# A change to a kernel

A Trainium2 kernel in raw Bass. Each change is traced through the code before it is run; then its result is given, and at the end why.

## The inputs

From the reference program:

~~~python
D_MODEL = 1024
BATCH = 1
SEQ = 512
DEPTH = 1
N_MEM = 256
A_HEADS = 4
A_HEAD_DIM = 64
A_V_DIM = 2 * A_HEAD_DIM
B_GROUPS = ((128, 1), (512, 4), (2048, 16))
B_HEADS_PER_GROUP = 4
B_HEAD_DIM = 128
C_HEADS = 4
C_HEAD_DIM = 128
N_BRANCHES = 3
BRANCH_WIDTH = 512
D_FF = -(-8 * D_MODEL // (3 * 256)) * 256
Q_BLOCK = 128
EPS = 1e-6
ALIBI_MAX_BIAS = 8.0
A_QK_COLS = A_HEADS * 2 * A_HEAD_DIM
A_V_COLS = A_HEADS * A_V_DIM
B_COLS = len(B_GROUPS) * B_HEADS_PER_GROUP * B_HEAD_DIM
C_Q_COLS = C_HEADS * C_HEAD_DIM
IN_SIZES = (A_QK_COLS, A_QK_COLS, A_V_COLS, B_COLS, B_COLS, B_COLS, C_Q_COLS)
D_IN = sum(IN_SIZES)
DEPTH_2 = 2
CHUNK = 64
D_MIX = D_MODEL
D_A = D_MIX // 2
D_B = D_MIX - D_A
HGRN_KDIM = 128
HGRN_HEADS = D_A // HGRN_KDIM
HGRN_VDIM = D_A // HGRN_HEADS
POOL_WINDOWS = (2, 4, 8, 16)
POOL_GROUPS = len(POOL_WINDOWS)
POOL_CH = D_B // POOL_GROUPS
D_IN_2 = 4 * D_A + D_B
D_FF_2 = ((8 * D_MODEL // 3) + 127) // 128 * 128
XA_HEADS = 4
def setup_inputs(seed=0):
    out = dict(first_inputs(seed))
    for name, value in second_inputs(seed + 1).items():
        if name != "x":
            out[name + "_2"] = value
    return out
def setup_inputs(seed=0):
    import zlib
    import numpy as np
    out = dict(_drawn_inputs(seed))
    spreads = {}
    factors = {'b_gate': 8.0,
     'a_q_norm': 4.396,
     'a_k_norm': 4.758,
     'a_lambda_k1': 8.0,
     'a_lambda_q2': 8.0,
     'a_subln': 4.902,
     'b_q_norm': 8.0,
     'b_k_norm': 8.0,
     'mem_norm': 8.0,
     'c_q_norm': 8.0,
     'c_k_norm': 8.0,
     'norm_ffn': 2.847,
     'xa_norm_2': 5.387,
     'mem_norm_2': 3.686,
     'ffn2_norm_2': 4.833}
    for name, (base, spread) in spreads.items():
        noise = np.random.default_rng([zlib.crc32(name.encode()), seed]).standard_normal(out[name].shape)
        drawn = base * np.exp(spread * noise) if base else spread * noise
        out[name] = __import__('jax').numpy.asarray(drawn.astype(out[name].dtype))
    for name, factor in factors.items():
        out[name] = (out[name] * factor).astype(out[name].dtype)
    return out
~~~

## The kernel

This version passes the check below. Parts that the changes do not touch are left out, as marked.

~~~python
import math
from contextlib import ExitStack
import numpy as np
import concourse.bass as bass
from concourse import mybir
P = 128
F32 = mybir.dt.float32
F32R = mybir.dt.float32r
U8 = mybir.dt.uint8
ACT = mybir.ActivationFunctionType
ALU = mybir.AluOpType
AX = mybir.AxisListType
T = 512
NT = T // P
D = 1024
DC = D // P
NM = 256
NF = 2816 // P
EPS = 1e-6
NHEAD = 4
# ... lines 21 to 26 stand in the diff
KB = 1024
def column_plan():
    plan, at = {}, 0
# ... lines 30 to 40 left out
class Schedule:
    def __init__(self):
        self.steps = []
        self.units = []
        self.njobs = 0
# ... lines 46 to 52 stand in the diff
        if kind in ("refresh", "memfresh", "hsq"):
            a["sq"] = self.nsq % SQS
            a["sq_free"] = self.sq_reader.get(a["sq"])
            self.nsq += 1
            self.sq_reader[a["sq"]] = (("hsum", a["id"]) if kind == "hsq" else
                                       ("xs" if kind == "refresh" else "ms", (a["n"], a["m"])))
        if kind in ("refresh", "memfresh") and a["m"] == 0:
# ... lines 60 to 69 stand in the diff
    def job(self, tile0, nk, /, **a):
        j = self.njobs
        self.njobs += 1
        self.step("job", j=j, tile0=tile0, nk=nk, **a)
        norms, self.norms = self.norms, []
        for kind, n in norms:
            self.step(kind, n=n)
        self.step("evac", j=j, tile0=tile0, nk=nk, **a)
        self.flush()
        return j
    def column(self, name, l, column, /, **a):
        t0 = len(self.units) * UT
        self.unit(name, l, [(k, column) for k in range(DC)])
        return self.job(t0, DC, **a)
# ... lines 84 to 89 left out
def spread(work, slots):
    state = [0, 0]
    def fill():
        state[1] += 1
        upto = len(work) * min(state[1], slots) // slots
        while state[0] < upto:
            state[0] += 1
            work[state[0] - 1]()
    return fill
def build_schedule():
    s = Schedule()
    step, column = s.step, s.column
    step("setup")
# ... lines 103 to 108 stand in the diff
        s.defer(lambda: step("hnorm", id=id, src=src, gain=gain, ones=ones, n=n, dim=dim, sq=sq))
    def vturn(**a):
        s.defer(lambda: step("vturn", **a))
    needx = {k: [("xl", (0, k))] for k in range(DC)}
    for h in range(NHEAD):
        for w, (c, g) in enumerate((("Q", "a_q_norm"), ("K", "a_k_norm"))):
            j = column("w_in", 0, 4 * w + h, rhs="x", n=T, evac="scale", dst=("A" + c, h), need=needx)
            needx = {}
            hnorm(("A" + c, h), ("A" + c, h), g, "halves", T, 64, [("evac", j)])
        j = column("w_in", 0, 8 + h, rhs="x", n=T, evac="scale", dst=("VT", h % 2), free=[("v", ("A", h - 2))] if h >= 2 else [])
        vturn(id=("A", h), src=("VT", h % 2), nt=NT, dst=("AV", h), need=("evac", j))
# ... lines 120 to 148 stand in the diff
                for m in (2 * jj, 2 * jj + 1):
                    gate_chunk(n, m, gate_dst(m))
# ... lines 151 to 156 left out
    def b_jobs(h):
        out = []
        for g in range(3):
            for w, (c, gain) in enumerate((("Q", "b_q_norm"), ("K", "b_k_norm"))):
                def go(g=g, w=w, c=c, gain=gain):
                    dst = (f"B{c}{h % 2}", g)
                    free = [("score", b_tiles[h - 2][-1]["i"])] if h >= 2 else []
# ... lines 164 to 171 left out
                      dfree=[("pv", b_tiles[h - 2][-1]["i"])] if h >= 2 else [])
            out.append(go)
        return out
    b_tiles = [[dict(kind="B", h=h, t=t, need=[("hn", (f"B{c}{g}", h)) for c in "QK" for g in range(3)],
                     need_v=[("v", ("B", h, g)) for g in range(3)]) for t in range(NT)] for h in range(NHEAD)]
    a_tiles = [dict(kind="A", h=h, t=t, need=[("hn", ("AQ", h)), ("hn", ("AK", h))], need_v=[("v", ("A", h))])
               for h in range(NHEAD) for t in range(NT)]
# ... lines 179 to 214 left out
        vturn(id=("C", h), src=("VT", h % 2), nt=NM // P, dst=("CV", h), need=("evac", j))
    gates_c = [lambda m=m: gate_chunk(2, m, ("GC", m)) for m in range(DC)]
    gates_c[0]()
    attend([dict(kind="C", h=h, t=t, need=[("hn", ("CQ", h)), ("hn", ("CK", h))], need_v=[("v", ("C", h))])
            for h in range(NHEAD) for t in range(NT)], gates_c[1:])
# ... lines 220 to 223 left out
        need = {k: [("ylo", k)] for k in range(DC)} if m == 0 else {}
# ... lines 225 to 241 left out
    for l in range(LAYERS):
# ... lines 243 to 245 left out
        needx = {k: [("xl", (norm, k))] for k in range(DC)}
# ... lines 247 to 298 left out
        rest = heads_out(0)
        first, second = memory(1 + l, 1, f"mem_norm_2_{l}"), []
        rest[0]()
        rest[1]()
        jk = []
# ... lines 304 to 322 left out
        rest = heads_out(1)
# ... lines 324 to 335 left out
        s.norms.append(("rstd", norm))
        needx, jq = {k: [("xl", (norm, k))] for k in range(DC)}, {}
        queries = []
# ... lines 339 to 353 stand in the diff
            j = column("xa_wo_2", l, m, rhs="xo", n=T, evac="resid", m=m, c=1.0, need=need)
            step("refresh", n=norm, m=m, gain=f"ffn2_norm_2_{l}", need=("evac", j))
# ... lines 356 to 375 left out
RAISES = {
# ... lines 377 to 379 left out
    "dve": ["setup", "xs", "xl", "rstd", "ms", "ml", "rstdm", "evac", "x", "hrec", "hn", "max", "nmax", "pn", "pvd",
            "olo", "y", "ylo", "fg", "fu", "fm", "fhh", "fhl", "fin", "hprep", "qkt", "lvd", "ho", "hgated",
# ... lines 382 to 393 stand in the diff
        def sig(name, key=None):
            counts.mark(name, key)
            last[engine_of[name]] = (sems[name], counts.now[name])
            return sems[name], 1
        def on(name, key=None):
            return sems[name], counts.value(name, key)
# ... lines 400 to 403 left out
        def fixed(name, shape, dt=F32):
            size = int(np.prod(shape[1:])) * (1 if dt == U8 else 4)
            t = nc.alloc_sbuf_tensor_at(name, shape, dt, offset=top[0])
            top[0] += (size + 31) // 32 * 32
            return t
# ... lines 409 to 411 left out
        X = fixed("x_res", [P, DC, T])
        xh_at = top[0]
        XH = fixed("x_hi", [P, DC, T], F32R)
        XL = fixed("x_lo", [P, DC, T], F32R)
# ... lines 416 to 419 left out
        cols = fixed("cols", [P, NCOL])
        ones = fixed("ones", [P, P])
        halves = fixed("halves", [P, P])
# ... lines 423 to 429 stand in the diff
            assert arena + kb * KB + size <= nc.sbuf_usable_end, (name, kb, size, nc.sbuf_usable_end - arena)
            return nc.alloc_sbuf_tensor_at(name, shape, dt, offset=arena + int(kb * KB))
        masks_f = area("masks_f", 0, [P, 7, P])
        AQ, AK, AV = (area(n, o, [P, NHEAD, T]) for n, o in (("a_q", 0), ("a_k", 8), ("a_v", 16)))
        AO = area("a_out", 42, [P, NHEAD, T])
        OAH, OAL = (area(n, o, [P, NHEAD, T], F32R) for n, o in (("oa_hi", 0), ("oa_lo", 8)))
        BQ = [area(f"b_q{s}", o, [P, 3, T]) for s, o in ((0, 24), (1, 0))]
# ... lines 437 to 443 stand in the diff
        OCH, OCL = (area(n, o, [P, NHEAD, T], F32R) for n, o in (("oc_hi", 0), ("oc_lo", 8)))
        GC = area("gate_c", 54, [P, DC, T])
        MRAW = area("mem_raw", 16, [P, DC, NM])
# ... lines 447 to 449 left out
        ML2 = nc.alloc_sbuf_tensor_at("mem2_lo", [P, DC, NM], F32R, offset=xh_at + 8 * KB)
        def mem_tensors(n, m):
            if n == 0:
# ... lines 453 to 458 stand in the diff
        VT = area("vt_sb", 94, [P, 2, T])
        GT = area("gate_sb", 98, [P, 2, T])
# ... lines 461 to 464 left out
        HK = area("h_k", 8, [P, 2, T])
        HS = area("h_suf", 12, [P, 2, T])
        QT, KT = (area(n, o, [P, 2, T]) for n, o in (("h_qt", 16), ("h_kt", 20)))
# ... lines 468 to 479 left out
        XQ = area("x_q", 8, [P, DC, T])
        XK = area("x_k", 0, [P, DC, NM])
        XV = area("x_v", 24, [P, DC, NM])
        XOH, XOL = (area(n, o, [P, DC, T], F32R) for n, o in (("xo_hi", 32), ("xo_lo", 48)))
# ... lines 484 to 497 left out
        LAM = small[:, 4:5]
        def lb(l, m):
            return small[:, 28 + 8 * l + m:29 + 8 * l + m]
# ... lines 501 to 507 stand in the diff
        TR = flat[:, 2 * T:4 * T]
        O = PS[:, 7, :]
        def bank(j):
            return PS[:, 4 + j % 3, :]
        def job_done(a):
# ... lines 513 to 518 stand in the diff
        block = ctx.enter_context(nc.Block())
        @block.sync
        def _(sp):
            sp.dma_start(X[:, :, :], dram["x"]).then_inc(sems["d_x"], 16)
            step = RAW * RING
            def load(i, c):
                if not (isinstance(i, int) and i * step + c < RAW):
                    sp.wait_ge(sems["unit_ready"], i * step + (c - RAW + 1))
                src = dram["weights"][bass.ds(i * step + c, 1)].rearrange("a p n -> (a p) n")
                sp.dma_start(raw[c % RAW][:, :], src).then_inc(raw_landed[c % RAW], 16)
# ... lines 529 to 539 left out
            sp.wait_ge(sems["d_out"], 16 * DC)
# ... lines 541 to 565 left out
            for c in range(NU % step):
                split(NU // step, c, c + 1 < NU % step)
# ... lines 568 to 576 stand in the diff
                return pe.matmul(out, lo, xhi, start=False, stop=stop)
            def norm_sum(kind, norm):
# ... lines 579 to 581 left out
                wait_free("O")
# ... lines 583 to 585 left out
            for kind, a in SCHEDULE.steps:
                if kind == "setup":
                    pe.wait_ge(sems["d_consts"], 96)
# ... lines 589 to 594 left out
                elif kind == "job":
# ... lines 596 to 600 left out
                    for k in range(a["nk"]):
# ... lines 602 to 611 left out
                        mm = three(out, hi, lo, xhi[:, k, 0:n], xlo[:, k, 0:n], k == 0, k == a["nk"] - 1)
                        if c == UT - 1:
                            mm.then_inc(*sig("unit_free", tile // UT))
                        elif k == a["nk"] - 1:
                            mm.then_inc(*sig("job_mid", a["j"]))
                elif kind == "hnorm":
                    pe.wait_ge(*on("hsq", a["id"]))
                    wait_free("O")
                    lhs = halves if a["ones"] == "halves" else ones
                    pe.matmul(O[:, 0:a["n"]], lhs[:, :], SQ[:, a["sq"], 0:a["n"]], start=True, stop=True)\
                        .then_inc(*sig("hsum", a["id"]))
# ... lines 623 to 667 stand in the diff
                    for key in a["need_v"]:
                        pe.wait_ge(*on(*key))
                    wait_free("O")
                    if what == "A":
                        for c in range(NT):
                            mm = pe.matmul(O, AV[:, h, c * P:(c + 1) * P], PT[:, c, :], start=(c == 0), stop=(c == NT - 1))
                    elif what == "B":
                        v = BV[h % 2]
                        pe.matmul(O, v[:, 0, 0:P], PT[:, 0, :], start=True, stop=False)
                        for g in (1, 2):
                            for c in range(NT):
                                tt = slice(c * P, (c + 1) * P)
                                pe.matmul(O[:, tt], v[:, g, tt], PT[:, 3 + g, tt], start=False, stop=False,
                                          skip_group_check=True)
                        for c in range(1, NT):
                            mm = pe.matmul(O, v[:, 0, c * P:(c + 1) * P], PT[:, c, :], start=False, stop=(c == NT - 1))
                    elif what == "C":
                        for c in range(2):
                            mm = pe.matmul(O, CV[:, h, c * P:(c + 1) * P], PT[:, c, :], start=(c == 0), stop=(c == 1))
                    else:
# ... lines 688 to 705 stand in the diff
                                c = 2 * jj + w
                                pe.wait_ge(sems["unit_ready"], i * 4 + (u0 + c + 1))
                                if not isinstance(i, int):
                                    pe.wait_ge(sems[name], i * 2 + (first + jj - 1))
                                for k in range(DC):
# ... lines 711 to 714 left out
                                    mm = three(PS[:, c, :], whi[r][:, cc], wlo[r][:, cc], XH[:, k, :], XL[:, k, :],
                                               k == 0, k == DC - 1)
                                mm.then_inc(sems["unit_free"], 1)
                                if isinstance(i, int) and jj == 0 and w == 0:
                                    norm_sum("rstd", n)
                    gate_up(0)
                    with pe.Fori(1, NF // 2) as i:
# ... lines 722 to 733 stand in the diff
                        if 1 <= li <= 7:
                            size = 1 << (li - 1)
                            for c in range(NT):
                                def second(ap):
                                    return ap.rearrange("p (b two h) -> p b two h", two=2, h=size)[:, :, 1, :]
                                mm = pe.matmul(second(out[:, o + c * P:o + (c + 1) * P]), k[:, hh, c * P:(c + 1) * P],
# ... lines 740 to 747 left out
                        for sc, t0, t1, at in pairs:
                            w = (t1 - t0) * P
# ... lines 750 to 756 stand in the diff
                    pe.wait_ge(*on("v", (l, 2 * pr + hh)))
                    wait_free("O")
# ... lines 759 to 764 left out
                    for t, group in enumerate(terms):
                        for x, (sc, w) in enumerate(group):
                            mm = pe.matmul(O[:, t * P:(t + 1) * P], v[:, sc * P:(sc + 1) * P], w, start=(x == 0),
                                           stop=(x == len(group) - 1))
                    mm.then_inc(*sig("ho_mm", (l, 2 * pr + hh)))
# ... lines 770 to 773 left out
                    pe.wait_ge(sems["d_poolw"], 16 * (l + 1))
# ... lines 775 to 778 left out
        def _(act):
            def copy(out, in_, scale=1.0):
                return act.activation(out, in_, ACT.Copy, scale=scale)
# ... lines 782 to 785 left out
            for kind, a in SCHEDULE.steps:
# ... lines 787 to 789 left out
                        act.dma_start(t[tuple([slice(None)] * len(t.shape))], dram[name]).then_inc(sems["d_consts"], 16)
# ... lines 791 to 797 left out
                        act.wait_ge(sems["d_x"], 16)
                        act.wait_ge(sems["d_consts"], 96)
# ... lines 800 to 814 left out
                                .then_inc(sems["d_mem"], 16)
                elif kind == "memfresh":
                    n, m = a["n"], a["m"]
                    act.wait_ge(sems["d_mem"], 16 * (2 * n + 1))
# ... lines 819 to 832 left out
                elif kind == "hnorm":
# ... lines 834 to 837 left out
                    act.activation(sd[:, 0:a["n"]], O[:, 0:a["n"]], ACT.Sqrt, bias=EPS,
                                   scale=1.0 / a["dim"]).then_inc(*sig("hsd", a["id"]))
                    sd_reader[0] = a["id"]
                elif kind == "vturn":
                    act.wait_ge(*on("vt", a["id"]))
                    for key in a.get("dfree", []):
                        act.wait_ge(*on(*key))
                    copy(buf(a["dst"]), TR[:, 0:a["nt"] * P]).then_inc(*sig("v", a["id"]))
                elif kind == "gate":
                    act.wait_ge(*on(*a["need"]))
# ... lines 848 to 873 stand in the diff
                    i, t, nk = a["i"], a["t"], kinds[a["kind"]]
                    act.wait_ge(*on("turned", i))
                    if t == 0 and i:
                        act.wait_ge(*on("pv", i - 1))
                    copy(PT[:, 0:nk, t * P:(t + 1) * P],
                         TR[:, 0:nk * P].rearrange("p (c q) -> p c q", c=nk)).then_inc(*sig("pt", i))
                elif kind == "pv":
                    i, h, what = a["i"], a["h"], a["kind"]
                    if what == "X":
# ... lines 883 to 889 stand in the diff
                elif kind == "split":
                    for key in a["need"]:
                        act.wait_ge(*on(*key))
                    hi = (OAH if a["dst"][0] == "OA" else MIXH)[:, a["dst"][1], :]
                    copy(hi, buf(a["src"])).then_inc(*sig("ohi", a["id"]))
                elif kind == "evac" and a["evac"] == "branch" and a["b"] == 2:
                    act.wait_ge(*on("y", (2, a["m"])))
                    copy(YH[:, a["m"], :], X[:, a["m"], :]).then_inc(*sig("yhi", a["m"]))
                elif kind == "reload":
                    act.wait_ge(*on("ylo", DC - 1))
                    act.wait_ge(*own("act"))
                    act.dma_start(X[:, :, :], dram["x"]).then_inc(sems["d_reload"], 16)
# ... lines 902 to 928 left out
        def _(dve):
            def after_own():
                if "dve" in last:
                    dve.wait_ge(*own("dve"))
# ... lines 933 to 935 left out
            for kind, a in SCHEDULE.steps:
                if kind == "setup":
                    dve.wait_ge(sems["d_consts"], 96)
# ... lines 939 to 988 left out
                elif kind == "evac":
# ... lines 990 to 997 left out
                        dve.tensor_tensor(buf(a["dst"])[:, 0:a["n"]], out, r, ALU.mult).then_inc(*sig("evac", a["j"]))
                    elif a["evac"] == "resid":
                        if a["rhs"] == "y" and m == 0:
                            dve.wait_ge(sems["d_reload"], 16)
# ... lines 1002 to 1004 left out
                        dve.tensor_tensor(FG[:, :], out, X[:, m, :], ALU.add).then_inc(*sig("evac", a["j"]))
# ... lines 1006 to 1008 left out
                    else:
# ... lines 1010 to 1013 left out
                            dve.tensor_tensor(y, out, y, ALU.mult).then_inc(*sig("evac", a["j"]))
                        else:
                            g = buf(a["gate"])
                            dve.tensor_tensor(g, out, g, ALU.mult).then_inc(*sig("evac", a["j"]))
                            after_own()
                            dve.tensor_tensor(y, y, g, ALU.add).then_inc(*sig("y", (b, m)))
# ... lines 1020 to 1023 left out
                elif kind == "hnorm":
# ... lines 1025 to 1027 left out
                    dve.wait_ge(*on("hsd", a["id"]))
                    dve.reciprocal(rec[:, 0:n], sd[:, 0:n]).then_inc(*sig("hrec", a["id"]))
                    after_own()
                    dve.scalar_tensor_tensor(buf(a["src"]), buf(a["src"]), gain_of(a["gain"]), rec[:, 0:n],
# ... lines 1032 to 1041 stand in the diff
                    n = 1
# ... lines 1043 to 1071 stand in the diff
                    else:
                        dve.tensor_scalar(p, p, rs[:, 0:1], None, ALU.mult).then_inc(*sig("pn", i))
                elif kind == "pv":
                    h, what = a["h"], a["kind"]
                    after_own()
                    if what == "A":
# ... lines 1078 to 1084 stand in the diff
                                              ALU.subtract).then_inc(*sig("olo", key))
                    else:
                        hi, lo = parts["O" + what]
                        dve.wait_ge(*on("ohi", out_key(a)))
                        dve.tensor_tensor(lo[:, h, :], O, hi[:, h, :].bitcast(F32), ALU.subtract)\
                            .then_inc(*sig("olo", out_key(a)))
                elif kind == "split":
# ... lines 1092 to 1094 left out
                    dve.wait_ge(*on("ohi", a["id"]))
                    dve.tensor_tensor(lo[:, c, :], buf(a["src"]), hi[:, c, :].bitcast(F32), ALU.subtract)\
# ... lines 1097 to 1117 left out
                        dve.tensor_tensor(FU[:, :], PS[:, 2 * jj + 1, :], RSTD[:, :], ALU.mult).then_inc(sems["fu"], 1)
                        dve.wait_ge(sems["silu"], i * 2 + (silu0 + jj + 1))
                        dve.wait_ge(sems["fu"], at("fu"))
# ... lines 1121 to 1136 left out
                elif kind == "hprep":
                    l, pr = a["l"], a["pr"]
                    after_own()
                    dve.memset(HS[:, :, :], 1.0).then_inc(*sig("hprep", (l, pr, "s")))
                    for hh in range(2):
# ... lines 1142 to 1145 left out
                        dve.tensor_scalar(HF[pr][:, hh, :], HF[pr][:, hh, :], one_minus_lb(l, h), lb(l, h),
                                          ALU.mult, ALU.add).then_inc(*sig("hprep", (l, pr) if hh else (l, pr, "f")))
                elif kind == "level":
                    l, pr, li = a["l"], a["pr"], a["li"]
# ... lines 1150 to 1167 stand in the diff
                        after_own()
                        dve.tensor_tensor(s[:, :, 0, :], s[:, :, 0, :],
                                          b[:, :, 1, size - 1:size].broadcast_to([P, nb, size]), ALU.mult)\
                            .then_inc(*sig("qkt", (l, pr, "s", li)))
                        after_own()
                        dve.tensor_tensor(b[:, :, 1, :], b[:, :, 1, :],
                                          b[:, :, 0, size - 1:size].broadcast_to([P, nb, size]), ALU.mult)\
                            .then_inc(*sig("qkt", (l, pr, "p", li)))
                    src = S if li % 2 == 0 else TR
                    tiles = src.rearrange("p (c t) -> p c t", t=P)
# ... lines 1178 to 1180 left out
                    if li == 0:
                        dve.tensor_tensor(ad, tiles, ident[:, :].rearrange("p (a t) -> p a t", a=1)
                                          .broadcast_to([P, 2 * NT, P]), ALU.mult).then_inc(*sig("lvd", (l, pr, li)))
                    elif li <= 7:
# ... lines 1185 to 1188 left out
                        dve.copy_predicated(second(ad), mask, second(tiles)).then_inc(*sig("lvd", (l, pr, li)))
                    elif li == 8:
                        dve.tensor_copy(A128[:, :, :, :].rearrange("p a c t -> p a (c t)"),
                                        src.rearrange("p (a t) -> p a t", a=2)[:, :, 0:2 * P])\
                            .then_inc(*sig("lvd", (l, pr, li)))
# ... lines 1194 to 1199 stand in the diff
                    dve.wait_ge(*on("ho_mm", (a["l"], h)))
                    dve.tensor_copy(HO[a["pr"]][:, a["hh"], :], O).then_inc(*sig("ho", (a["l"], h)))
# ... lines 1202 to 1205 left out
                    dve.tensor_tensor(HO[a["pr"]][:, a["hh"], :], HO[a["pr"]][:, a["hh"], :], HG[a["pr"]][:, a["hh"], :], ALU.mult)\
# ... lines 1207 to 1232 left out
                elif kind == "final":
                    for m in range(DC):
                        after_own()
                        dve.scalar_tensor_tensor(X[:, m, :], X[:, m, :], col("final_norm_2", m), RSTD[:, :],
                                                 ALU.mult, ALU.mult).then_inc(*sig("fin", m))
# ... lines 1238 to 1243 left out
def distance_constants():
    pos = tokens_by_residue(np.arange(T))
    dist = np.abs(pos[:, None] - pos[None, :]).astype(np.float32)
# ... lines 1247 to 1253 stand in the diff
    for h in range(NHEAD):
        g0 = np.where(dist <= 64, -slopes_b[0, h] * dist, out_of).reshape(NT, P, T).transpose(1, 0, 2)
# ... lines 1256 to 1262 stand in the diff
    masks = []
    for li in range(7):
        h = 1 << li
# ... lines 1266 to 1271 left out
    bias_a, bias_b = distance_constants()
# ... lines 1273 to 1277 left out
    for u, (name, l, tiles) in enumerate(SCHEDULE.units):
# ... lines 1279 to 1307 left out
        dram = {k: nc.dram_tensor(f"in_{k}", a.shape, mybir.dt.from_np(a.dtype), kind="ExternalInput").ap()
                for k, a in arrays.items()}
# ... lines 1310 to 1316 left out
~~~

## The check

Each version is built for the chip and then run in the instruction-level simulator with its race detector on. The run must end, and the outputs must be finite and agree with the reference within bounds. A version can fail by a data race, a semaphore race, a deadlock, NaN or inf, wrong values, a read of memory that it has not written, or a refusal by the build. The simulator fills memory that was never written with NaN and refuses most reads of bytes that still belong to an earlier tile.

## Change 1, to the kernel above

~~~diff
--- before.py
+++ after.py
@@ -21,6 +21,8 @@
 UT = 8
 RAW = 3
 SQS = 2
+BIAS_SLOTS = 4
+SPS = 4
 RING = 4
 LAMBDA_INIT = 0.8 - 0.6 * math.exp(0.0)
 LAYERS = 2
@@ -46,7 +48,6 @@
         self.nsq = 0
         self.sq_reader = {}
         self.last_sum = None
-        self.nbias = 0
         self.norms = []
         self.later = []
     def step(self, kind, /, **a):
@@ -60,10 +61,6 @@
             a["ssum_free"] = self.last_sum
         if kind in ("rstd", "rstdm"):
             self.last_sum = ("sum", (kind, a["n"]))
-        if kind == "bias":
-            self.nbias += 1
-        if kind == "score":
-            a["nbias"] = self.nbias
         self.steps.append((kind, a))
     def unit(self, name, l, tiles):
         self.units.append((name, l, tiles))
@@ -103,6 +100,8 @@
     for m in range(DC):
         step("refresh", n=0, m=m, gain="norm_mix")
     s.norms.append(("rstd", 0))
+    for i in range(BIAS_SLOTS):
+        step("bias", kind="A", i=i, h=0, t=i)
     def hnorm(id, src, gain, ones, n, dim, need):
         step("hsq", id=id, src=src, n=n, need=need)
         sq = s.steps[-1][1]["sq"]
@@ -120,29 +119,41 @@
     def gate_chunk(n, m, dst, free=()):
         j = column("w_gate", 0, 8 * n + m, rhs="x", n=T, evac="scale", dst=dst, free=list(free))
         step("gate", n=n, m=m, dst=dst, need=("evac", j))
-    i = 0
+    ntiles = 0
     def attend(tiles, work, after_pv=None):
-        nonlocal i
-        fill = spread(work, 2 * len(tiles))
+        nonlocal ntiles
+        kind = tiles[0]["kind"]
+        ahead = 1 if kind in "AB" else 2
+        before = ntiles - 1
+        fill = spread(work, 2 * len(tiles) - (4 if kind == "X" else 0))
+        def turn(a):
+            step("turn", **a)
+            fill()
+            if a["t"] == NT - 1:
+                step("pv", **a)
+                if after_pv:
+                    after_pv(a["h"])
         for k, a in enumerate(tiles):
-            a["i"] = i
-            if a["t"] == 0 and a["kind"] in "AB":
-                step("bias", kind=a["kind"], h=a["h"], after=("nmax", i - 1) if i else None)
+            a["i"] = ntiles
+            if k < SPS and before >= 0:
+                a["before"] = before
+            if k >= ahead:
+                step("probs", **tiles[k - ahead])
             step("score", **a)
+            if kind in "AB":
+                bias(ntiles + BIAS_SLOTS)
             fill()
-            if k:
-                step("turn", **tiles[k - 1])
-                fill()
-                if a["t"] == 0:
-                    step("pv", **tiles[k - 1])
-                    if after_pv:
-                        after_pv(tiles[k - 1]["h"])
-            i += 1
-        fill()
-        step("turn", **tiles[-1])
-        step("pv", **tiles[-1])
-        if after_pv:
-            after_pv(tiles[-1]["h"])
+            if k >= ahead:
+                turn(tiles[k - ahead])
+            ntiles += 1
+        for a in tiles[-ahead:]:
+            step("probs", **a)
+        for a in tiles[-ahead:]:
+            turn(a)
+    def bias(i):
+        if i < 2 * NHEAD * NT:
+            kind, rest = ("A", i) if i < NHEAD * NT else ("B", i - NHEAD * NT)
+            step("bias", kind=kind, i=i, h=rest // NT, t=rest % NT)
     def branch(n, o, gate_dst, gates_done):
         for jj in range(DC // 2):
             if not gates_done:
@@ -339,15 +350,14 @@
         for c in range(DC):
             def go(c=c):
                 nonlocal needx
-                jq[c] = column("xa_wq_2", l, c, rhs="x", n=T, evac="scale", dst=("XQ", c), need=needx)
+                column("xa_wq_2", l, c, rhs="x", n=T, evac="scale", dst=("XQ", c), need=needx)
+                jq[c] = s.njobs - 1
                 needx = {}
             queries.append(go)
         for go in queries[:4]:
             go()
-        for h in range(NHEAD):
-            attend([dict(kind="X", h=h, t=t, l=l, need=[("evac", jq[2 * h + 1]), ("evac", jk[2 * h + 1])],
-                         need_v=[("v", ("X", l, 2 * h + 1))]) for t in range(NT)],
-                   {0: queries[4:6], 1: queries[6:7], 2: queries[7:8]}.get(h, []))
+        attend([dict(kind="X", h=h, t=t, l=l, need=[("evac", jk[2 * h + 1])], queries=(jq, 2 * h + 1),
+                     need_v=[("v", ("X", l, 2 * h + 1))]) for h in range(NHEAD) for t in range(NT)], queries[4:])
         norm += 1
         for m in range(DC):
             need = {k: [("olo", ("X", l, k))] for k in range(DC)} if m == 0 else {}
@@ -382,12 +392,13 @@
             "pooled", "ptmp"],
     "pool": ["unit_hi", "unit_ready"],
 }
-DMAS = ["d_x", "d_consts", "d_bias", "d_mem", "d_reload", "d_poolw", "d_out"]
+DMAS = ["d_x", "d_consts", "d_mem", "d_reload", "d_poolw", "d_out"]
 def program(nc, dram, counts):
     ctx = ExitStack()
     with ctx:
         sems = {n: ctx.enter_context(nc.semaphore(n)) for ns in RAISES.values() for n in ns}
         sems.update({n: ctx.enter_context(nc.semaphore(n)) for n in DMAS})
+        d_bias = [ctx.enter_context(nc.semaphore(f"d_bias{k}")) for k in range(BIAS_SLOTS)]
         raw_landed = [ctx.enter_context(nc.semaphore(f"raw_landed{k}")) for k in range(RAW)]
         engine_of = {n: e for e, ns in RAISES.items() for n in ns}
         last = {}
@@ -423,7 +434,7 @@
         ident = fixed("ident", [P, P])
         masks = fixed("masks", [P, 7, P], U8)
         poolrec = fixed("poolrec", [P, 4, 16])
-        small = fixed("small", [P, 64])
+        small = fixed("small", [P, 96])
         arena = top[0]
         def area(name, kb, shape, dt=F32):
             size = int(np.prod(shape[1:])) * 4
@@ -437,7 +448,7 @@
         BK = [area(f"b_k{s}", o + 6, [P, 3, T]) for s, o in ((0, 24), (1, 0))]
         BV = [area(f"b_v{s}", o + 12, [P, 3, T]) for s, o in ((0, 24), (1, 0))]
         OBH, OBL = (area(n, o, [P, NHEAD, T], F32R) for n, o in (("ob_hi", 42), ("ob_lo", 50)))
-        BIAS = area("bias", 58, [P, NT * 768])
+        BIAS = area("bias", 58, [P, BIAS_SLOTS, 768])
         CQ = area("c_q", 24, [P, NHEAD, T])
         CK = area("c_k", 32, [P, NHEAD, NM])
         CV = area("c_v", 36, [P, NHEAD, NM])
@@ -453,6 +464,7 @@
                 return MRAW[:, m, :], MH, ML
             return MRAW2[m // 4][:, m % 4, :], MH2, ML2
         SP = area("probs", 70, [P, 2, 1024])
+        SP4 = SP[:, :, :].rearrange("p a n -> p (a n)").rearrange("p (a n) -> p a n", a=SPS)
         PT = area("probs_t", 78, [P, 6, T])
         SD = area("sd", 90, [P, T])
         REC = area("rec", 92, [P, T])
@@ -501,7 +513,8 @@
         def one_minus_lb(l, m):
             return small[:, 32 + 8 * l + m:33 + 8 * l + m]
         def pair_of(first, i):
-            return small[:, first + 2 * (i % 2):first + 2 * (i % 2) + 2]
+            return small[:, first + 2 * (i % SPS):first + 2 * (i % SPS) + 2]
+        MAX, NEG_MAX, TOTAL, RECIP = 48, 56, 64, 72
         PS = ctx.enter_context(nc.psum_tensor("ps", [P, 8, T], F32))
         flat = PS[:, :, :].rearrange("p b n -> p (b n)")
         S = flat[:, 0:2 * T]
@@ -513,6 +526,10 @@
             end = a["tile0"] + a["nk"]
             return on("unit_free", end // UT - 1) if end % UT == 0 else on("job_mid", a["j"])
         jobs = [a for k, a in SCHEDULE.steps if k == "job"]
+        def probs(a):
+            return SP[:, a["i"] % 2, :] if a["kind"] in "AB" else SP4[:, a["i"] % SPS, :]
+        def score_bank(a):
+            return ((0, 1), S) if a["kind"] in "AB" else ((a["i"] % 2,), PS[:, a["i"] % 2, 0:NM])
         kinds = {"A": 4, "B": 6, "C": 2, "X": 2}
         def out_key(a):
             return ("X", a["l"], 2 * a["h"]) if a["kind"] == "X" else (a["kind"], a["h"])
@@ -568,9 +585,9 @@
         @block.tensor
         def _(pe):
             free = {}
-            def wait_free(slot):
-                if slot in free:
-                    pe.wait_ge(*on(*free[slot]))
+            def wait_free(*slots):
+                for step in {free[slot]: 1 for slot in slots if slot in free}:
+                    pe.wait_ge(*on(*step))
             def three(out, hi, lo, xhi, xlo, start, stop):
                 pe.matmul(out, hi, xhi, start=start, stop=False)
                 pe.matmul(out, hi, xlo, start=False, stop=False)
@@ -623,45 +640,52 @@
                     free["O"] = ("hsd", a["id"])
                 elif kind == "vturn":
                     pe.wait_ge(*on(*a["need"]))
-                    wait_free("T")
+                    wait_free("T0")
                     src = buf(a["src"])
                     for t in range(a["nt"]):
                         mm = pe.transpose(TR[:, t * P:(t + 1) * P], src[:, t * P:(t + 1) * P], ident[:, :])
                     mm.then_inc(*sig("vt", a["id"]))
-                    free["T"] = ("v", a["id"])
+                    free["T0"] = ("v", a["id"])
                 elif kind == "score":
                     i, h, t, what = a["i"], a["h"], a["t"], a["kind"]
                     if t == 0:
                         for key in a["need"]:
                             pe.wait_ge(*on(*key))
-                    wait_free("S")
+                        if what == "X":
+                            jq, c = a["queries"]
+                            pe.wait_ge(*on("evac", jq[c]))
+                    slots, sc = score_bank(a)
+                    wait_free(*(f"S{b}" for b in slots))
                     tt = slice(t * P, (t + 1) * P)
                     if what == "A":
                         for c in range(2):
                             r = slice(64 * c, 64 * c + 64)
-                            mm = pe.matmul(S[:, c * T:(c + 1) * T], AQ[r, h, tt], AK[r, h, :], start=True, stop=True)
+                            mm = pe.matmul(sc[:, c * T:(c + 1) * T], AQ[r, h, tt], AK[r, h, :], start=True, stop=True)
                     elif what == "B":
                         q, k = BQ[h % 2], BK[h % 2]
-                        pe.matmul(S[:, 0:T], q[:, 0, tt], k[:, 0, :], start=True, stop=True)
+                        pe.matmul(sc[:, 0:T], q[:, 0, tt], k[:, 0, :], start=True, stop=True)
                         for g in (1, 2):
                             o = T + (g - 1) * P
-                            mm = pe.matmul(S[:, o:o + P], q[:, g, tt], k[:, g, tt], start=True, stop=True)
+                            mm = pe.matmul(sc[:, o:o + P], q[:, g, tt], k[:, g, tt], start=True, stop=True)
                     elif what == "C":
-                        mm = pe.matmul(S[:, 0:NM], CQ[:, h, tt], CK[:, h, :], start=True, stop=True)
+                        mm = pe.matmul(sc, CQ[:, h, tt], CK[:, h, :], start=True, stop=True)
                     else:
                         for c in range(2):
-                            mm = pe.matmul(S[:, 0:NM], XQ[:, 2 * h + c, tt], XK[:, 2 * h + c, :],
+                            mm = pe.matmul(sc, XQ[:, 2 * h + c, tt], XK[:, 2 * h + c, :],
                                            start=(c == 0), stop=(c == 1))
                     mm.then_inc(*sig("score", i))
-                    free["S"] = ("nmax", i) if what in "AB" else ("exp", i)
+                    for b in slots:
+                        free[f"S{b}"] = ("nmax", i) if what in "AB" else ("exp", i)
                 elif kind == "turn":
                     i = a["i"]
                     pe.wait_ge(*on("pn", i))
-                    wait_free("T")
+                    wait_free("T0", "T1") if a["kind"] == "B" else wait_free("T0")
                     for c in range(kinds[a["kind"]]):
-                        mm = pe.transpose(TR[:, c * P:(c + 1) * P], SP[:, i % 2, c * P:(c + 1) * P], ident[:, :])
+                        mm = pe.transpose(TR[:, c * P:(c + 1) * P], probs(a)[:, c * P:(c + 1) * P], ident[:, :])
                     mm.then_inc(*sig("turned", i))
-                    free["T"] = ("pt", i)
+                    free["T0"] = ("pt", i)
+                    if a["kind"] == "B":
+                        free["T1"] = ("pt", i)
                 elif kind == "pv":
                     i, h, what = a["i"], a["h"], a["kind"]
                     pe.wait_ge(*on("pt", i))
@@ -688,18 +712,17 @@
                         for c in range(2):
                             mm = pe.matmul(O, XV[:, 2 * h, c * P:(c + 1) * P], PT[:, c, :], start=(c == 0), stop=(c == 1))
                         mm.then_inc(*sig("pv", (i, 0)))
-                        wait_free("T")
+                        wait_free("T1")
                         for c in range(2):
-                            mm = pe.matmul(TR[:, 0:T], XV[:, 2 * h + 1, c * P:(c + 1) * P], PT[:, c, :],
+                            mm = pe.matmul(TR[:, T:2 * T], XV[:, 2 * h + 1, c * P:(c + 1) * P], PT[:, c, :],
                                            start=(c == 0), stop=(c == 1))
-                        free["T"] = ("olo", ("X", a["l"], 2 * h + 1))
+                        free["T1"] = ("olo", ("X", a["l"], 2 * h + 1))
                     mm.then_inc(*sig("pv", i))
                     free["O"] = ("pvd", ("A", h)) if what == "A" else ("olo", out_key(a))
                 elif kind == "ffn":
                     n, u0 = a["n"], a["unit0"]
                     fg0, fu0 = counts.value("fg", ("base", n)), counts.value("fu", ("base", n))
-                    for slot in "ST":
-                        wait_free(slot)
+                    wait_free("S0", "S1", "T0", "T1")
                     def gate_up(i):
                         for jj in range(2):
                             for w, (name, first) in enumerate((("fg", fg0), ("fu", fu0))):
@@ -722,12 +745,13 @@
                         gate_up(i)
                     for u in range(2 * NF):
                         counts.mark("unit_free", u0 + u)
-                    free["S"] = free["T"] = ("fu", ("end", n))
+                    for slot in ("S0", "S1", "T0", "T1"):
+                        free[slot] = ("fu", ("end", n))
                 elif kind == "level":
                     l, pr, li = a["l"], a["pr"], a["li"]
-                    slot, out = ("S", S) if li % 2 == 0 else ("T", TR)
+                    slots, out = (("S0", "S1"), S) if li % 2 == 0 else (("T0", "T1"), TR)
                     pe.wait_ge(*on("hprep", (l, pr)) if li == 0 else on("qkt", (l, pr, li)))
-                    wait_free(slot)
+                    wait_free(*slots)
                     q, k = (HQ[pr], HK) if li == 0 else (QT, KT)
                     for hh in range(2):
                         o = hh * T
@@ -750,7 +774,8 @@
                             mm = pe.matmul(out[:, o + at * P:o + at * P + w], k[:, hh, sc * P:(sc + 1) * P],
                                            q[:, hh, t0 * P:t1 * P], start=True, stop=True)
                     mm.then_inc(*sig("lev", (l, pr, li)))
-                    free[slot] = ("lvd", (l, pr, li))
+                    for slot in slots:
+                        free[slot] = ("lvd", (l, pr, li))
                 elif kind == "hout":
                     l, pr, hh = a["l"], a["pr"], a["hh"]
                     pe.wait_ge(*on("lvd", (l, pr, 9)))
@@ -848,26 +873,26 @@
                     act.activation(buf(a["dst"]), buf(a["dst"]), ACT.Sigmoid,
                                    bias=col("b_gate", 8 * a["n"] + a["m"])).then_inc(*sig("gate", (a["n"], a["m"])))
                 elif kind == "bias":
-                    if a["after"]:
-                        act.wait_ge(*on(*a["after"]))
-                    w = NT * (T if a["kind"] == "A" else 768)
-                    act.dma_start(BIAS[:, 0:w], dram["bias" + a["kind"]][a["h"]]).then_inc(sems["d_bias"], 16)
+                    i, w = a["i"], T if a["kind"] == "A" else 768
+                    if i >= BIAS_SLOTS:
+                        act.wait_ge(*on("nmax", i - BIAS_SLOTS))
+                    act.dma_start(BIAS[:, i % BIAS_SLOTS, 0:w], dram["bias" + a["kind"]][a["h"], :, a["t"]])\
+                        .then_inc(d_bias[i % BIAS_SLOTS], 16)
                 elif kind == "score":
                     i, what = a["i"], a["kind"]
                     act.wait_ge(*on("nmax", i))
-                    nmx, tot = pair_of(48, i), pair_of(52, i)
+                    nmx, tot = pair_of(NEG_MAX, i), pair_of(TOTAL, i)
                     if what == "A":
                         for c in range(2):
-                            p = SP[:, i % 2, c * T:(c + 1) * T]
+                            p = probs(a)[:, c * T:(c + 1) * T]
                             act.activation(p, p, ACT.Exp, bias=nmx[:, c:c + 1], accum_out=tot[:, c:c + 1])\
                                 .then_inc(*sig("exp", i))
                     elif what == "B":
-                        p = SP[:, i % 2, 0:768]
+                        p = probs(a)[:, 0:768]
                         act.activation(p, p, ACT.Exp, bias=nmx[:, 0:1], accum_out=tot[:, 0:1]).then_inc(*sig("exp", i))
                     else:
-                        if i >= 2:
-                            act.wait_ge(*on("turned", i - 2))
-                        act.activation(SP[:, i % 2, 0:NM], S[:, 0:NM], ACT.Exp, bias=nmx[:, 0:1],
+                        act.wait_ge(*on("turned", a.get("before", i - SPS)))
+                        act.activation(probs(a)[:, 0:NM], score_bank(a)[1], ACT.Exp, bias=nmx[:, 0:1],
                                        scale=1.0 if what == "C" else 256 ** -0.5,
                                        accum_out=tot[:, 0:1]).then_inc(*sig("exp", i))
                 elif kind == "turn":
@@ -883,7 +908,7 @@
                         act.wait_ge(*on("pv", (i, 0)))
                         copy(XOH[:, 2 * h, :], O).then_inc(*sig("ohi", out_key(a)))
                         act.wait_ge(*on("pv", i))
-                        copy(XOH[:, 2 * h + 1, :], TR[:, 0:T]).then_inc(*sig("ohi", ("X", a["l"], 2 * h + 1)))
+                        copy(XOH[:, 2 * h + 1, :], TR[:, T:2 * T]).then_inc(*sig("ohi", ("X", a["l"], 2 * h + 1)))
                     elif what != "A":
                         act.wait_ge(*on("pv", i))
                         copy(parts["O" + what][0][:, h, :], O).then_inc(*sig("ohi", out_key(a)))
@@ -1032,10 +1057,10 @@
                                              ALU.mult, ALU.mult).then_inc(*sig("hn", a["id"]))
                 elif kind == "score":
                     i, t, what = a["i"], a["t"], a["kind"]
-                    mx, nmx = pair_of(44, i), pair_of(48, i)
-                    after_own()
-                    if t == 0 and what in "AB":
-                        dve.wait_ge(sems["d_bias"], 16 * a["nbias"])
+                    mx, nmx = pair_of(MAX, i), pair_of(NEG_MAX, i)
+                    after_own()
+                    if what in "AB":
+                        dve.wait_ge(d_bias[i % BIAS_SLOTS], 16 * (i // BIAS_SLOTS + 1))
                     if i >= 2 and what in "AB":
                         dve.wait_ge(*on("turned", i - 2))
                     dve.wait_ge(*on("score", i))
@@ -1043,29 +1068,29 @@
                     if what == "A":
                         n = 2
                         for c in range(2):
-                            dve.tensor_tensor_reduce(SP[:, i % 2, c * T:(c + 1) * T], S[:, c * T:(c + 1) * T],
-                                                     BIAS[:, t * T:(t + 1) * T], 1.0, -1e30, ALU.add, ALU.max,
+                            dve.tensor_tensor_reduce(probs(a)[:, c * T:(c + 1) * T], S[:, c * T:(c + 1) * T],
+                                                     BIAS[:, i % BIAS_SLOTS, 0:T], 1.0, -1e30, ALU.add, ALU.max,
                                                      mx[:, c:c + 1]).then_inc(*sig("max", i))
                     elif what == "B":
-                        dve.tensor_tensor_reduce(SP[:, i % 2, 0:768], S[:, 0:768], BIAS[:, t * 768:(t + 1) * 768],
+                        dve.tensor_tensor_reduce(probs(a)[:, 0:768], S[:, 0:768], BIAS[:, i % BIAS_SLOTS, :],
                                                  1.0, -1e30, ALU.add, ALU.max, mx[:, 0:1]).then_inc(*sig("max", i))
                     else:
-                        dve.tensor_reduce(mx[:, 0:1], S[:, 0:NM], AX.X, ALU.max).then_inc(*sig("max", i))
+                        dve.tensor_reduce(mx[:, 0:1], score_bank(a)[1], AX.X, ALU.max).then_inc(*sig("max", i))
                     after_own()
                     dve.tensor_scalar(nmx[:, 0:n], mx[:, 0:n], -(256 ** -0.5) if what == "X" else -1.0, None,
                                       ALU.mult).then_inc(*sig("nmax", i))
-                elif kind == "turn":
+                elif kind == "probs":
                     i, what = a["i"], a["kind"]
-                    tot, rs = pair_of(52, i), pair_of(56, i)
+                    tot, rs = pair_of(TOTAL, i), pair_of(RECIP, i)
                     n = 2 if what == "A" else 1
                     w = kinds[what] * P
                     after_own()
                     dve.wait_ge(*on("exp", i))
                     dve.reciprocal(rs[:, 0:n], tot[:, 0:n]).then_inc(*sig("ptmp", ("r", i)))
                     after_own()
-                    p = SP[:, i % 2, 0:w]
+                    p = probs(a)[:, 0:w]
                     if what == "A":
-                        q = SP[:, i % 2, T:2 * T]
+                        q = probs(a)[:, T:2 * T]
                         dve.tensor_scalar(q, q, rs[:, 1:2], LAM, ALU.mult, ALU.mult).then_inc(*sig("ptmp", ("q", i)))
                         after_own()
                         dve.scalar_tensor_tensor(p, p, rs[:, 0:1], q, ALU.mult, ALU.subtract).then_inc(*sig("pn", i))
@@ -1078,7 +1103,7 @@
                         dve.wait_ge(*on("pv", a["i"]))
                         dve.tensor_copy(AO[:, h, :], O).then_inc(*sig("pvd", ("A", h)))
                     elif what == "X":
-                        for c, src in ((0, O), (1, TR[:, 0:T])):
+                        for c, src in ((0, O), (1, TR[:, T:2 * T])):
                             key = ("X", a["l"], 2 * h + c)
                             dve.wait_ge(*on("ohi", key))
                             dve.tensor_tensor(XOL[:, 2 * h + c, :], src, XOH[:, 2 * h + c, :].bitcast(F32),
@@ -1150,18 +1175,6 @@
                     def blocks(t, h):
                         return t[:, :, :].rearrange("p a t -> p (a t)").rearrange("p (b two h) -> p b two h", two=2, h=h)
                     q, pre, size = HQ[pr], HF[pr], 1 << max(li - 1, 0)
-                    if li == 1:
-                        after_own()
-                        dve.tensor_tensor(QT[:, :, :], q[:, :, :], pre[:, :, :], ALU.mult)\
-                            .then_inc(*sig("qkt", (l, pr, "q", li)))
-                        dve.tensor_copy(KT[:, :, :], HK[:, :, :]).then_inc(*sig("qkt", (l, pr, li)))
-                    elif li > 1:
-                        after_own()
-                        dve.wait_ge(*on("lev", (l, pr, li - 1)))
-                        dve.tensor_tensor(blocks(QT, size)[:, :, 1, :], blocks(q, size)[:, :, 1, :],
-                                          blocks(pre, size)[:, :, 1, :], ALU.mult).then_inc(*sig("qkt", (l, pr, "q", li)))
-                        dve.tensor_tensor(blocks(KT, size)[:, :, 0, :], blocks(HK, size)[:, :, 0, :],
-                                          blocks(HS, size)[:, :, 0, :], ALU.mult).then_inc(*sig("qkt", (l, pr, li)))
                     if 1 <= li < 9:
                         b, s = blocks(pre, size), blocks(HS, size)
                         nb = 2 * T // (2 * size)
@@ -1194,6 +1207,19 @@
                     else:
                         dve.tensor_copy(A256[:, :, :, :].rearrange("p a c t -> p (a c t)"), src)\
                             .then_inc(*sig("lvd", (l, pr, li)))
+                    if li == 0:
+                        after_own()
+                        dve.tensor_tensor(QT[:, :, :], q[:, :, :], pre[:, :, :], ALU.mult)\
+                            .then_inc(*sig("qkt", (l, pr, "q", 1)))
+                        dve.tensor_copy(KT[:, :, :], HK[:, :, :]).then_inc(*sig("qkt", (l, pr, 1)))
+                    elif li < 9:
+                        size = 1 << li
+                        after_own()
+                        dve.tensor_tensor(blocks(QT, size)[:, :, 1, :], blocks(q, size)[:, :, 1, :],
+                                          blocks(pre, size)[:, :, 1, :], ALU.mult)\
+                            .then_inc(*sig("qkt", (l, pr, "q", li + 1)))
+                        dve.tensor_tensor(blocks(KT, size)[:, :, 0, :], blocks(HK, size)[:, :, 0, :],
+                                          blocks(HS, size)[:, :, 0, :], ALU.mult).then_inc(*sig("qkt", (l, pr, li + 1)))
                 elif kind == "hout":
                     h = 2 * a["pr"] + a["hh"]
                     after_own()
@@ -1247,7 +1273,7 @@
     out_of = np.float32(-1e30)
     slopes_a = [2.0 ** (-8.0 * (i + 1) / NHEAD) for i in range(NHEAD)]
     slopes_b = np.exp2(-8.0 * np.arange(1, 13, dtype=np.float32) / np.float32(12)).astype(np.float32).reshape(3, NHEAD)
-    bias_a = np.stack([(-np.float32(s) * dist).reshape(NT, P, T).transpose(1, 0, 2).reshape(P, -1) for s in slopes_a])
+    bias_a = np.stack([(-np.float32(s) * dist).reshape(NT, P, T).transpose(1, 0, 2) for s in slopes_a])
     sub = np.arange(P)
     rel = np.abs(sub[:, None] - sub[None, :])
     bias_b = []
@@ -1256,7 +1282,7 @@
         g1 = np.where(rel <= 64, -slopes_b[1, h] * (4 * rel).astype(np.float32), out_of)
         g2 = np.where(rel % 4 == 0, -slopes_b[2, h] * (4 * rel).astype(np.float32), out_of)
         rest = np.broadcast_to(np.concatenate([g1, g2], 1)[:, None, :], (P, NT, 2 * P))
-        bias_b.append(np.concatenate([g0, rest], 2).reshape(P, -1))
+        bias_b.append(np.concatenate([g0, rest], 2))
     return bias_a.astype(np.float32), np.stack(bias_b).astype(np.float32)
 def constants():
     t = np.arange(P)
~~~

### Trace

1. Hunks in order:
   - Constants `BIAS_SLOTS = 4` and `SPS = 4` are added.
   - The schedule loses `nbias`, and four `bias` steps are issued at the start.
   - `attend` gains `ahead` (1 for A and B, 2 for C and X), a `probs` step, `before`, and X slots of `2 * len(tiles) - 4`.
   - The X attention becomes one `attend` over 16 tiles with work `queries[4:]`. Its query need becomes `queries=(jq, 2 * h + 1)`.
   - `d_bias` becomes four semaphores, and `small` grows to 96 columns.
   - `BIAS` becomes [P, 4, 768], and `SP4` views SP as four slots of 512.
   - Scratch pairs rotate by 4 at columns 48, 56, 64 and 72.
   - PSUM slots S and T split into S0, S1, T0, T1 (banks 0 to 3). C and X scores use bank `i % 2`, and X's second output moves to bank 3.
   - The DVE work of `turn` moves to `probs`.
   - The level operands QT and KT are prepared at the end of the previous level.
   - Bias constants keep 4 dims.

2. Bias ring. Tile i is loaded by ACT into slot i % 4 under `act.wait_ge(*on("nmax", i - BIAS_SLOTS))`. DVE waits `16 * (i // BIAS_SLOTS + 1)` on that slot's semaphore. Tile 0 waits 16 on slot 0, tile 4 waits 32 on slot 0, and tile 31 waits 128 on slot 3. Could two DMAs in flight share a semaphore? The load of tile 4 is issued only after nmax 0, and DVE had already waited for 16 before producing it, so each semaphore has one DMA in flight. This keeps to what the Trainium skill's page "DMA: Bandwidth & Descriptors" asks: one semaphore per in-flight slot. In ACT's stream `bias(4)` follows score 0, whose own nmax wait is the same one. The loads end at i = 31, so GC at 54 KB, which overlaps BIAS at 58 to 70 KB, is not overwritten by a later load.

3. Shapes. `dram["bias..."][h, :, t]` on [NHEAD, P, NT, w] gives [P, w], with w = 512 or 768. BIAS is still 4 * 768 * 4 = 12288 bytes. `small` grows by 128 bytes; the full arena total cannot be formed from the printed lines. How `small` is filled is also left out.

4. Scratch pairs. `lb` ends at column 28 + 8 + 3 = 39 and `one_minus_lb` at 43, for m up to 3. MAX covers 48 to 55, NEG_MAX 56 to 63, TOTAL 64 to 71 and RECIP 72 to 79. Is TOTAL of tile i-4 overwritten before its reciprocal? For C and X, exp i waits `turned` of i-4 (or of `before`), which follows pn and so the reciprocal. For A and B, nmax i follows probs i-1 on DVE. NEG_MAX slot i % 4 is rewritten after probs i-4, which waited for exp i-4. All are ordered.

5. SP layouts. A and B halves are 1024 wide, C and X slots 512 wide. The first C tiles are i = 32 to 35 with `before` = 31, so each waits turned 31 and no B half is still being read. Tile 36 waits turned 32. Could this stall? PE issues score 34, turn 32, score 35, turn 33, score 36, turn 34, so turn 32 precedes what exp 36 needs. Turn 33 waits pt 32, which ACT issues after exp 34 and before exp 35. No cycle there.

6. PSUM. Score 32 goes to bank 0 after nmax 31, score 33 to bank 1, and score 34 to bank 0 after exp 32. exp i waits nmax i, so DVE's read and ACT's read of one bank are apart. The Trainium skill's page "PSUM — Partial Sum Buffer" asks for ordering per bank and quadrant, and this gives it. X's second output in bank 3 waits T1, last set by a level, the FFN, a B turn or the earlier X `olo`. B turns of 768 columns take T0 and T1. A turns of 512 columns and vturns fit in bank 2.

7. Levels. At li = 0 DVE writes QT and KT for level 1 from HQ, HF and HK, under `after_own()`. At li = 1 it writes those of level 2, after the "s" and "p" updates of level 1, which is the same arithmetic state as before. PE's level li reads QT and KT. The DVE wait for lev li before the `lvd` copy is in left-out lines, but the lvd copy needs that result. Level 8 prepares level 9, and nothing is prepared after 9. The keys "qkt" 1 to 9 all still exist.

8. X queries. `for go in queries[:4]: go()` emits jobs for chunks 0 to 3, which serves heads 0 and 1. Chunks 4 to 7 are the four works in `attend`. Are they all emitted before the scores that need them? `fill` uses `upto = len(work) * min(state[1], slots) // slots` with len 4 and slots 2 * 16 - 4 = 28, so the works run at fill numbers 7, 14, 21 and 28.

9. Counting fills: k = 0 makes 1, k = 1 makes the second, and each k >= 2 makes one after the score and one inside `turn`.
   - After k = 2 there are 4, after k = 7 there are 14, after k = 11 there are 22.
   - Head 2 starts at k = 8 with 14 fills done: 4 * 14 // 28 = 2, so chunks 4 and 5 are emitted just in time.
   - Head 3 starts at k = 12 with 22 fills done: 88 // 28 = 3, so only chunks 4, 5 and 6 are emitted.
   - Chunk 7 comes at fill 28. The k = 14 iteration makes fill 27 after its score and 28 in its turn, so the job lies behind scores 12, 13 and 14.

10. Following score k = 12 on PE: h = 3, t = 0, `jq, c = a["queries"]` gives c = 7, then `pe.wait_ge(*on("evac", jq[c]))`. By program time jq[7] is filled, so there is no KeyError. The awaited count includes the evac of chunk 7. That increment comes from DVE's `evac` step, which must wait for the job's matmuls by `job_done`. Those matmuls stand later in PE's own stream, after turn 12. PE is one instruction stream, so it cannot reach them. Evac counts are in step order, and no other evac can supply the missing increment while DVE sits behind it. PE stops for ever.

11. Does the removed form differ? It placed chunk 6 in head 1 and chunk 7 in head 2, before any score of head 3. The new spread lost that guarantee. The change to `s.njobs - 1` gives the same job number, since the deferred works printed are only steps.

12. Weighing: bias, PSUM, SP and level rotations are ordered by the lines quoted. The left-out code could hold an old "S" or "T" slot name, which is not shown. The one certain fault, on every schedule, is PE waiting in layer 0's X score k = 12 for a job that its own stream issues three scores later. The forecast is a deadlock.

Verdict before the run: it deadlocks (chance of passing: 4 in 100).

### Result

The version deadlocked.

~~~text
DeadlockException: Deadlock detected!
simulate(): machine quiescent with 7 timeline(s) still parked — deadlock:
  Core 0: PE waits for DVE, DVE waits for PE.
  The program has branches, so an instruction said to be still to come may never run.
  Core 0: PE is stuck at I-7540 (EventSemaphore, just before kernel.py:674): evac (Sem138) is 183 and must be >= 184. DVE I-16568 (TensorTensor, kernel.py:1023) would add 1, but comes 18 instructions after I-16538, where DVE is stuck; 92 more instructions would add to it.
  Core 0: DVE is stuck at I-16538 (TensorReduce, kernel.py:1078): score (Sem104) is 60 and must be >= 61. PE I-7542 (Matmult, kernel.py:674) would add 1, but comes 2 instructions after I-7540, where PE is stuck; 19 more instructions would add to it.
  Core 0: SP is stuck at I-17978 (FusedRegOps, just before kernel.py:545): unit_ready (Sem163) is 290 and must be >= 291. PL I-381 (TensorTensor, kernel.py:572) adds 1 on each pass of its loop, and PL is stuck in that loop at I-399; 13 more instructions would add to it.
  Core 0: PL is stuck at I-399 (RegisterAlu, just before kernel.py:572): unit_free (Sem100) is 287 and must be >= 288. PE I-7594 (Matmult, kernel.py:594) would add 1, but comes 45 instructions after I-7540, where PE is stuck; 158 more instructions would add to it.
  Core 0: ACT is stuck at I-13546 (EventSemaphore, just before kernel.py:895): nmax (Sem143) is 60 and must be >= 61. DVE I-16540 (TensorScalarPtr, kernel.py:1080) would add 1, but comes 1 instruction after I-16538, where DVE is stuck; 19 more instructions would add to it.
~~~

## Trying a fix

Steps 9 and 10 found this fault. Tile 60 is score k = 12: PE wants evac 184, chunk 7's increment, and DVE wants score 61, which only tile 60's matmul gives. A repair must emit chunk 7 by fill 22, before that score.

~~~diff
--- before.py
+++ after.py
@@ -126,5 +126,5 @@
         ahead = 1 if kind in "AB" else 2
         before = ntiles - 1
-        fill = spread(work, 2 * len(tiles) - (4 if kind == "X" else 0))
+        fill = spread(work, 2 * len(tiles) - (10 if kind == "X" else 0))
         def turn(a):
             step("turn", **a)
~~~

With 22 slots the four works run at fills 6, 11, 17 and 22. Chunks 4 and 5 precede head 2, which has 14 fills before it; chunks 6 and 7 precede head 3, which has 22. There is no spare fill, but the count is fixed. Each chunk has its own XQ part, and PSUM banks and sizes stay. The remaining risk is a fault behind the deadlock, in the later tiles, the FFN or layer 1. Chance of passing: 86 in 100.

The patched version passed the check.

The run confirms that the deadlock is gone and that the check meets no second fault behind it, in layer 1 or the FFN either; the patched version was not run on a chip. The patch cures the fault. It adds no wait and gives up only the later placing of the four columns, over 28 fills. Issuing all eight columns before `attend`, where `queries[:4]` is issued now, would also put each job ahead of the wait for it; that form was not run.

## Why change 1 failed

The deciding rule comes from the code: one engine's stream runs its waits in order, so the increment that a wait needs must not depend, directly or through another engine, on work that stands behind that wait. Before the change the lists per head kept this order by construction. A chip would likely hang as well, since the Trainium skill's page "Debugging Trainium Hangs" names unsatisfiable semaphore waits as a cause; this was not run there.

The trace in hindsight. Steps 9 and 10 decided it, and they hold. The "three scores later" of step 12 counts score 12 itself: the matmuls of scores 12, 13 and 14 stand between the wait and the job, as step 9 has it. Steps 3 and 7 rested partly on left-out lines (how `small` is filled, the DVE wait for `lev`), and step 12 left open an old "S" or "T" slot name. The patched version differs from the failing one only in the slot count, so the check raised none of these against it; what they do on a chip was not run.

To carry over. When per-head work lists are merged into one list spread over a loop, compute the trip at which each item is issued and compare it with the first trip whose wait needs it, in each engine's stream that holds both the wait and work that the awaited increment depends on.
